# A change to a kernel

A Trainium2 kernel in Tile. Each change is traced through the code before it is run; then its result is given, and at the end why.

## The inputs

From the reference program:

~~~python
D_MODEL = 1024
BATCH = 1
SEQ = 256
DEPTH = 2
CHUNK = 64
N_MIXERS = 2
N_CONV_LAYERS = (DEPTH + 1) // 2
N_RET_LAYERS = DEPTH // 2
CONV_WIDTH = 31
RET_HEADS = 4
RET_QK_DIM = D_MODEL
RET_V_DIM = 2 * D_MODEL
RET_HEAD_QK = RET_QK_DIM // RET_HEADS
RET_HEAD_V = RET_V_DIM // RET_HEADS
ROPE_BASE = 10000.0
N_GROUPS = 4
EXPERTS_PER_GROUP = 8
N_EXPERTS = N_GROUPS * EXPERTS_PER_GROUP
TOP_K_IN_GROUP = 2
EXPERT_FF = D_MODEL // 2
DEEPNORM_ALPHA = (2.0 * DEPTH) ** 0.25
DEEPNORM_BETA = (8.0 * DEPTH) ** -0.25
LN_EPS = 1e-5
kernel_name = "hybrid_conv_retention_hmoe_deepnorm"
_drawn_inputs = setup_inputs
def setup_inputs(seed: int = 0) -> dict:
    key = jax.random.key(seed)
    ks = jax.random.split(key, 26)
    D, F = D_MODEL, EXPERT_FF
    nrm = jax.random.normal
    f32 = jnp.float32
    x = nrm(ks[0], (BATCH, SEQ, D), f32)
    offset = jax.random.randint(ks[1], (BATCH, 1), 0, 4096, dtype=jnp.int32)
    positions = (offset + jnp.arange(SEQ, dtype=jnp.int32)[None, :]).astype(jnp.int32)
    Lc, Lr = N_CONV_LAYERS, N_RET_LAYERS
    return {
        "x": x,
        "positions": positions,
        "conv_w_pw1": nrm(ks[2], (Lc, D, 2 * D), f32) * D ** -0.5,
        "conv_b_pw1": nrm(ks[3], (Lc, 2 * D), f32) * 0.02,
        "conv_w_dw": nrm(ks[4], (Lc, CONV_WIDTH, D), f32) * CONV_WIDTH ** -0.5,
        "conv_b_dw": nrm(ks[5], (Lc, D), f32) * 0.02,
        "conv_ln_g": 1.0 + 0.05 * nrm(ks[6], (Lc, D), f32),
        "conv_ln_b": nrm(ks[7], (Lc, D), f32) * 0.02,
        "conv_w_pw2": nrm(ks[8], (Lc, D, D), f32) * D ** -0.5 * DEEPNORM_BETA,
        "conv_b_pw2": nrm(ks[9], (Lc, D), f32) * 0.02,
        "ret_w_qkvg": nrm(ks[10], (Lr, D, 2 * RET_QK_DIM + 2 * RET_V_DIM), f32) * D ** -0.5,
        "ret_gn_g": 1.0 + 0.05 * nrm(ks[11], (Lr, RET_V_DIM), f32),
        "ret_gn_b": nrm(ks[12], (Lr, RET_V_DIM), f32) * 0.02,
        "ret_w_o": nrm(ks[13], (Lr, RET_V_DIM, D), f32) * RET_V_DIM ** -0.5 * DEEPNORM_BETA,
        "ln1_g": 1.0 + 0.05 * nrm(ks[14], (DEPTH, D), f32),
        "ln1_b": nrm(ks[15], (DEPTH, D), f32) * 0.02,
        "ln2_g": 1.0 + 0.05 * nrm(ks[16], (DEPTH, D), f32),
        "ln2_b": nrm(ks[17], (DEPTH, D), f32) * 0.02,
        "moe_w_grp": nrm(ks[18], (DEPTH, D, N_GROUPS), f32) * D ** -0.5,
        "moe_b_grp": nrm(ks[19], (DEPTH, N_GROUPS), f32) * 0.01,
        "moe_w_route": nrm(ks[20], (DEPTH, D, N_EXPERTS), f32) * D ** -0.5,
        "moe_b_route": nrm(ks[21], (DEPTH, N_EXPERTS), f32) * 0.01,
        "moe_w_gate": nrm(ks[22], (DEPTH, N_EXPERTS, D, F), f32) * D ** -0.5,
        "moe_w_up": nrm(ks[23], (DEPTH, N_EXPERTS, D, F), f32) * D ** -0.5,
        "moe_w_down": nrm(ks[24], (DEPTH, N_EXPERTS, F, D), f32) * F ** -0.5 * DEEPNORM_BETA,
    }
def setup_inputs(seed=0):
    import zlib
    import numpy as np
    out = dict(_drawn_inputs(seed))
    spreads = {}
    factors = {'conv_b_pw1': 5.773,
     'conv_b_dw': 4.317,
     'conv_ln_g': 3.234,
     'conv_ln_b': 6.319,
     'conv_b_pw2': 3.246,
     'ret_gn_g': 4.44,
     'ret_gn_b': 8.0,
     'moe_b_grp': 8.0,
     'moe_b_route': 6.7}
    for name, (base, spread) in spreads.items():
        noise = np.random.default_rng([zlib.crc32(name.encode()), seed]).standard_normal(out[name].shape)
        drawn = base * np.exp(spread * noise) if base else spread * noise
        out[name] = __import__('jax').numpy.asarray(drawn.astype(out[name].dtype))
    for name, factor in factors.items():
        out[name] = (out[name] * factor).astype(out[name].dtype)
    return out
~~~

## The kernel

This version passes the check below. Parts that the changes do not touch are left out, as marked.

~~~python
import math
from collections import deque
from contextlib import ExitStack
import concourse.bass as bass
import concourse.tile as tile
from concourse import mybir
from concourse.masks import make_identity
from concourse._compat import with_exitstack
F32 = mybir.dt.float32
F32R = mybir.dt.float32r
BF = mybir.dt.bfloat16
I32 = mybir.dt.int32
AF = mybir.ActivationFunctionType
OP = mybir.AluOpType
AX = mybir.AxisListType
P = 128
D = 1024
T = 256
KT = 8
DEPTH = 2
NE = 32
FF = 512
CAP = 64
CW = 31
NH = 4
VD = 2048
ALPHA = (2.0 * DEPTH) ** 0.25
EPS = 1e-5
RING = 10
YB = 2
NPOOL, NPE = 10, 3
NCC = 261
DKN = 384
class Weights:
    def __init__(self, nc, ringp, splitp, pieces):
        self.nc, self.ringp, self.splitp, self.pieces = nc, ringp, splitp, pieces
        self.loaded = 0
        self.tiles, self.parts = {}, {}
        self.order = [i for i, (_, sp) in enumerate(pieces) if sp]
        self.nsplit = 0
        self.at = 0
    def load(self, n=1):
        for _ in range(n):
            if self.loaded == len(self.pieces):
                return
            src = self.pieces[self.loaded][0]
            t = self.ringp.tile([P, 2048], F32, tag="ring", name=f"w{self.loaded}")
            v = t.rearrange("p (a b) -> p a b", a=src.shape[1])
            self.nc.sync.dma_start(v, src)
            self.tiles[self.loaded] = v
            self.loaded += 1
    def ahead(self, n):
        done = sum(1 for i in self.order[:self.nsplit] if i >= self.at)
        while done < n and self.nsplit < len(self.order) and self.order[self.nsplit] < self.loaded:
            i = self.order[self.nsplit]
            w = self.tiles.pop(i)
            hi = self.splitp.tile([P, 2048], F32R, tag="hi", name=f"h{i}").rearrange("p (a b) -> p a b", a=w.shape[1])
            lo = self.splitp.tile([P, 2048], F32R, tag="lo", name=f"l{i}").rearrange("p (a b) -> p a b", a=w.shape[1])
            self.nc.scalar.activation(hi, w, AF.Copy)
            self.nc.vector.tensor_tensor(lo, w, hi.bitcast(F32), op=OP.subtract)
            self.parts[i] = (hi, lo)
            self.nsplit += 1
            done += 1
            self.load()
    def take(self):
        i = self.at
        if self.pieces[i][1]:
            if i not in self.parts:
                self.ahead(1)
            self.at += 1
            self.ahead(1)
            return self.parts.pop(i)
        self.at += 1
        return self.tiles.pop(i)
def col_pieces(w, cols, rows, split):
    v = w.rearrange("(k p) f -> p k f", p=P)
    return [(v[:, 4 * r:4 * r + 4, 512 * c:512 * c + 512], split) for c, r in zip(cols, rows)]
@with_exitstack
def trunk(ctx, tc, a, out):
    nc = tc.nc
    ET = mybir.EngineType
    V, S, G, PE = nc.vector, nc.scalar, nc.gpsimd, nc.tensor
    ctx.enter_context(tc.manual_schedule(engines={ET.PE, ET.Activation, ET.DVE, ET.Pool}))
    consts = ctx.enter_context(tc.tile_pool(name="consts", bufs=1))
    ringp = ctx.enter_context(tc.tile_pool(name="ring", bufs=RING))
    splitp = ctx.enter_context(tc.tile_pool(name="split", bufs=2))
    small = ctx.enter_context(tc.tile_pool(name="small", bufs=2))
    handp = ctx.enter_context(tc.tile_pool(name="hand", bufs=4))
    psum = ctx.enter_context(tc.tile_pool(name="psum", bufs=2, space=bass.MemoryType.PSUM))
    def acc1(name):
        return psum.tile([P, 512], F32, tag="acc", name=name, bufs=4)
    def hand(name, dt):
        return handp.tile([P, 4, T], dt, tag="hd", name=name)
    def sm1(name, dt=F32):
        return psum.tile([P, 512], dt, tag="sm", name=name, bufs=4)
    pieces = []
    pw1 = a["conv_w_pw1"][0].rearrange("(k p) f -> p k f", p=P)
    for j in range(4):
        for g in (1, 0):
            pieces.append((pw1[:, :, g * D + j * 256:g * D + j * 256 + 256], False))
    pieces += col_pieces(a["conv_w_pw2"][0], [0, 1, 0, 1], [0, 0, 1, 1], True)
    def moe_pieces(L):
        wg = a["moe_w_gate"][L].rearrange("e (p k) f -> e p k f", k=KT)
        wu = a["moe_w_up"][L].rearrange("e (p k) f -> e p k f", k=KT)
        wd = a["moe_w_down"][L].rearrange("e (p k) f -> e p k f", k=4)
        o = []
        for e in range(NE + 1):
            if e < NE:
                for j in range(2):
                    o.append((wg[e, :, 4 * j:4 * j + 4, :], True))
                    o.append((wu[e, :, 4 * j:4 * j + 4, :], True))
            if e:
                for j in range(2):
                    o.append((wd[e - 1, :, 2 * j:2 * j + 2, :], False))
        return o
    pieces += moe_pieces(0)
    pieces += col_pieces(a["ret_w_qkvg"][0], [c for c in range(12) for _ in range(2)], [0, 1] * 12, True)
    pieces += col_pieces(a["ret_w_o"][0], [0, 1] * 4, [0, 0, 1, 1, 2, 2, 3, 3], True)
    pieces += moe_pieces(1)
    W = Weights(nc, ringp, splitp, pieces)
    cur = consts.tile([P, 2, D], F32, name="cur")
    cstk = ExitStack()
    cp = cstk.enter_context(tc.tile_pool(name="conv", bufs=1))
    pt = cp.tile([P, KT, 36], F32, name="pt")
    S.dma_start(pt, a["conv_par"])
    xT = cp.tile([P, KT, T], F32, tag="xTt", name="xT")
# ... lines 127 to 131 left out
    cc = consts.tile([P, NCC], F32, name="cc")
    nc.sync.dma_start(cc, a["cc"])
    wrt = consts.tile([P, DEPTH, KT, 36], F32, name="wrt")
    nc.sync.dma_start(wrt, a["router_w"])
    brt = consts.tile([36, DEPTH], F32, name="brt")
    nc.sync.dma_start(brt, a["router_b"])
    iota = cc[:, 0:256]
    slot = cc[:, 256:257]
    invf = cc[:, 257:258]
    W.load(RING - 4)
    ident = consts.tile([P, P], F32, name="ident")
    make_identity(nc, ident)
    identb = consts.tile([P, P], BF, name="identb")
    G.tensor_copy(identb, ident)
    onesb = consts.tile([P, P], BF, name="onesb")
    G.memset(onesb, 1.0)
    onesf = consts.tile([P, P], F32, name="onesf")
    G.memset(onesf, 1.0)
    epsc = consts.tile([P, 1], F32, name="epsc")
    G.memset(epsc, EPS)
    hpi = consts.tile([P, 1], F32, name="hpi")
    G.memset(hpi, math.pi / 2)
    triub = consts.tile([P, P], BF, name="triub")
    cosT = consts.tile([P, T], F32, name="cosT")
    sinT = consts.tile([P, T], F32, name="sinT")
    def row_bcast(src, n):
        return bass.AP(tensor=src.tensor, offset=src.offset, ap=[[0, P], [1, n]])
    def load_ln(pool, which, L, tag="ln"):
        t = pool.tile([P, 2, D], F32, tag=tag, name=f"{which}{L}")
        nc.sync.dma_start(t[:, 0], row_bcast(a[which + "_g"][L], D))
        nc.sync.dma_start(t[:, 1], row_bcast(a[which + "_b"][L], D))
        return t[:, 0], t[:, 1]
    def layer_norm(tt, halves, g, b, name):
        st = small.tile([P, 2, 6], F32, tag="bst", name=name + "st")
        for n in range(2):
            V.bn_stats(st[:, n], halves[n])
        mv = small.tile([P, 2], F32, tag="mv", name=name + "mv")
        V.bn_aggr(mv, st)
        std = small.tile([P, 1], F32, tag="std", name=name + "sd")
# ... lines 171 to 174 left out
        r = small.tile([P, 1], F32, tag="rst", name=name + "r")
        V.reciprocal(r, std)
        V.scalar_tensor_tensor(cur[:, tt], cur[:, tt], r, b, op0=OP.mult, op1=OP.add)
    def transposes(tt, evac, perm=False):
        v = cur[:, tt].rearrange("t (p k) -> t k p", k=KT) if perm else cur[:, tt].rearrange("t (k p) -> t k p", p=P)
        for q in range(2):
            ps = sm1(f"tr{tt}{q}").rearrange("p (a b) -> p a b", a=4)
            for k in range(4):
                PE.transpose(ps[:, k], v[:, q * 4 + k], ident)
            evac(ps, tt, q)
    def rotary_tables(rp):
        if True:
            big = rp.tile([P, 2, D], F32, tag="ln", name="rot")
            big = big.rearrange("p a (b t) -> p (a b) t", t=T)
            pi = big[:, 0:2].rearrange("p a t -> p (a t)").bitcast(I32).rearrange("p (t two) -> p t two", two=2)
            src = a["positions"][0]
            nc.gpsimd.dma_start(pi, bass.AP(tensor=src.tensor, offset=src.offset, ap=[[0, P], [1, T]]).bitcast(I32).rearrange("p (t two) -> p t two", two=2))
            ang = big[:, 2]
            nc.gpsimd.tensor_copy(ang, pi[:, :, 0])
            nc.gpsimd.tensor_scalar(ang, ang, invf, None, op0=OP.mult)
            two_pi = 2.0 * math.pi
            import numpy as np
            def top(v, bits):
                m, ex = math.frexp(v)
                return math.ldexp(math.floor(m * 2.0 ** bits) / 2.0 ** bits, ex)
            c1 = top(two_pi, 12)
            c2 = top(two_pi - c1, 12)
            c3 = top(two_pi - c1 - c2, 12)
            c4 = float(np.float32(two_pi - c1 - c2 - c3))
            mag = 1.5 * 2.0 ** 23
            k = big[:, 3]
            tmp = big[:, 4]
            def rnd(o, i, m):
                nc.gpsimd.tensor_scalar(o, i, m, None, op0=OP.add)
                nc.gpsimd.tensor_scalar(o, o, m, None, op0=OP.subtract)
            def sub(part, c):
                nc.gpsimd.tensor_scalar(tmp, part, c, None, op0=OP.mult)
                nc.gpsimd.tensor_tensor(ang, ang, tmp, op=OP.subtract)
            nc.gpsimd.tensor_scalar(k, ang, 1.0 / two_pi, None, op0=OP.mult)
            rnd(k, k, mag)
            ka = big[:, 5]
            kb = big[:, 6]
            rnd(ka, k, mag * 2.0 ** 20)
            nc.gpsimd.tensor_tensor(k, k, ka, op=OP.subtract)
            rnd(kb, k, mag * 2.0 ** 10)
            nc.gpsimd.tensor_tensor(k, k, kb, op=OP.subtract)
            for part, c in ((ka, c1), (kb, c1), (ka, c2), (k, c1), (kb, c2), (ka, c3), (k, c2), (kb, c3),
                            (ka, c4), (k, c3), (kb, c4)):
                sub(part, c)
            nc.gpsimd.tensor_scalar(k, ang, 1.0 / two_pi, None, op0=OP.mult)
            rnd(k, k, mag)
            for c in (c1, c2, c3):
                sub(k, c)
            lim = 3.1415925
            nc.gpsimd.tensor_scalar(ang, ang, lim, -lim, op0=OP.min, op1=OP.max)
            def finish():
                nc.scalar.activation(sinT, ang, AF.Sin)
                nc.scalar.activation(tmp, ang, AF.Abs)
                nc.scalar.activation(cosT, tmp, AF.Sin, bias=hpi, scale=-1.0)
            return finish
    mark = {}
    def conv(front):
        bp2 = cp.tile([P, D], F32, name="bp2")
        nc.sync.dma_start(bp2, row_bcast(a["conv_b_pw2"][0], D))
        lg, lb = load_ln(cp, "ln1", 0)
        h = cp.tile([P, KT, T + CW - 1], F32, name="h")
        G.memset(h[:, :, 0:CW - 1], 0.0)
        cv = cp.tile([P, KT, T], F32, name="cv")
        shift = cp.tile([P, T], F32, name="shift")
        taps = list(range(CW))
        t_pe, t_po, t_dv = taps[:NPE], taps[NPE:NPE + NPOOL], taps[NPE + NPOOL:]
        dgs, sums, gps, ws = {}, {}, {}, {}
        stat = sm1("stat")
        def tap(c, k):
            return h[:, c, k:k + T], pt[:, c, k:k + 1]
        def diags(c):
            dgs[c] = cp.tile([P, NPE, P], F32, tag="dg", name=f"dg{c}", bufs=2)
            for i, k in enumerate(t_pe):
                S.activation(dgs[c][:, i], ident, AF.Copy, scale=pt[:, c, k:k + 1])
        def pointwise(c):
            j, ci = divmod(c, 2)
            if ci == 0:
                ws[j] = (W.take(), W.take())
            ps = sm1(f"pw1_{c}").rearrange("p (a b) -> p a b", a=2)
            for gi, w in ((1, ws[j][0]), (0, ws[j][1])):
                for kt in range(KT):
                    PE.matmul(ps[:, gi], w[:, kt, ci * P:(ci + 1) * P], xT[:, kt], start=kt == 0, stop=kt == KT - 1)
            if ci == 1:
                W.load(2)
            sg = cp.tile([P, T], F32, tag="sg", name=f"sg{c}", bufs=2)
            S.activation(sg, ps[:, 1], AF.Sigmoid, bias=pt[:, c, 35:36])
            V.scalar_tensor_tensor(h[:, c, CW - 1:], ps[:, 0], pt[:, c, 34:35], sg, op0=OP.add, op1=OP.mult)
        def side_taps(c):
            t = [cp.tile([P, T], F32, tag="gp", name=f"gp{c}", bufs=2)]
            for i, k in enumerate(t_po):
                src, wk = tap(c, k)
                if i:
                    t.append(cp.tile([P, T], F32, tag="gt", name=f"gt{c}_{k}", bufs=3))
                S.activation(t[-1], src, AF.Copy, scale=wk)
                if i:
                    G.tensor_tensor(t[0], t[0], t[-1], op=OP.add)
            gps[c] = t[0]
            sums[c] = (acc1(f"dwa{c}"), acc1(f"dwb{c}"))
            for i, k in enumerate(t_pe):
                PE.matmul(sums[c][0][:, :T], dgs[c][:, i], tap(c, k)[0], start=i == 0, stop=i == NPE - 1)
        def main_taps(c):
            for i, k in enumerate(t_dv):
                src, wk = tap(c, k)
                o = sums[c][1 - i % 2][:, :T]
                if i == 0:
                    V.tensor_scalar(o, src, wk, pt[:, c, 31:32], op0=OP.mult, op1=OP.add)
                else:
                    V.scalar_tensor_tensor(o, src, wk, o, op0=OP.mult, op1=OP.add)
        def merge(c):
            V.tensor_tensor(cv[:, c], sums[c][1][:, :T], gps[c], op=OP.add)
            V.tensor_tensor(cv[:, c], sums[c][0][:, :T], cv[:, c], op=OP.add)
            if c == 0:
                ps = sm1("shiftp")
                PE.matmul(ps[:, :T], onesf, cv[:, 0], start=True, stop=True)
                S.activation(shift, ps[:, :T], AF.Copy, scale=1.0 / P)
                V.tensor_tensor(cv[:, 0], cv[:, 0], shift, op=OP.subtract)
            sq = cp.tile([P, T], F32, tag="sq", name=f"sq{c}", bufs=2)
            S.activation(sq, cv[:, c], AF.Square)
            for tt in range(2):
                for i, src in enumerate((cv[:, c], sq)):
                    at = tt * 2 + i
                    PE.matmul(stat[:, at:at + 1], src[:, tt * P:(tt + 1) * P], onesf[:, 0:1],
                              start=c == 0 and at == 0, stop=c == KT - 1, skip_group_check=True)
        for c in range(KT + 2):
            if c < KT:
                diags(c)
                pointwise(c)
            if 1 <= c <= KT:
                if c > 1:
                    merge(c - 2)
                    G.tensor_tensor(gps[c - 1], gps[c - 1], shift, op=OP.subtract)
                main_taps(c - 1)
            if c < KT:
                side_taps(c)
            if c == 3:
                for tt in range(2):
                    S.activation(cur[:, tt], cur[:, tt], AF.Copy, scale=ALPHA)
                    G.tensor_tensor(cur[:, tt], cur[:, tt], bp2, op=OP.add)
            if c == 2:
                V.tensor_scalar(triub, iota[:, 0:P], cc[:, 258:259], None, op0=OP.is_gt)
        W.ahead(2)
        merge(KT - 1)
        accs = [[acc1(f"pw2_{tt}{n}") for n in range(2)] for tt in range(2)]
        for tt in range(2):
            for n in range(2):
                PE.matmul(accs[tt][n], ident, cur[:, tt, n * 512:(n + 1) * 512], start=True, stop=False)
        st = small.tile([P, 2, 2], F32, tag="cst", name="cst")
        S.activation(st, stat[:, 0:4].rearrange("p (a b) -> p a b", a=2), AF.Copy, scale=1.0 / D)
        var = small.tile([P, 2, 2], F32, tag="cst", name="cvar")
        V.tensor_tensor(var[:, :, 0], st[:, :, 0], st[:, :, 0], op=OP.mult)
        V.tensor_tensor(var[:, :, 1], st[:, :, 1], var[:, :, 0], op=OP.subtract)
        S.activation(var[:, :, 1], var[:, :, 1], AF.Sqrt, bias=epsc)
        V.reciprocal(st[:, :, 1], var[:, :, 1])
        V.tensor_tensor(st[:, :, 0], st[:, :, 0], st[:, :, 1], op=OP.mult)
        dg = cp.tile([P, 2, 2, P], F32, name="dgs")
        rows = sm1("rows").rearrange("p (i t) -> p i t", i=2)
        for i in (1, 0):
            for tt in range(2):
                V.tensor_scalar(dg[:, i, tt], ident, st[:, tt, i:i + 1], None, op0=OP.mult)
                PE.matmul(rows[:, i, tt * P:(tt + 1) * P], onesf, dg[:, i, tt], start=True, stop=True)
        sh = cp.tile([P, KT, T], F32R, tag="xTt", name="sh")
        sl = cp.tile([P, KT, T], F32R, name="sl")
        for q in range(4):
            s = slice(q * 2, q * 2 + 2)
            for i, op in ((1, OP.mult), (0, OP.subtract)):
                V.tensor_tensor(cv[:, s], cv[:, s], rows[:, None, i].to_broadcast([P, 2, T]), op=op)
            for c in (2 * q, 2 * q + 1):
                S.activation(cv[:, c], cv[:, c], AF.Silu, bias=pt[:, c, 33:34], scale=pt[:, c, 32:33])
            if q:
                parts(cv, sh, sl, q - 1)
        parts(cv, sh, sl, 3)
        project(lambda kt: sh[:, kt], lambda kt: sl[:, kt], 2, accs)
        for tt in range(2):
            layer_norm(tt, accs[tt], lg, lb, f"lnc{tt}")
            front(tt)
        cstk.close()
    def parts(cv, sh, sl, q):
        s = slice(q * 2, q * 2 + 2)
        V.tensor_copy(sh[:, s], cv[:, s])
        V.tensor_tensor(sl[:, s], cv[:, s], sh[:, s].bitcast(F32), op=OP.subtract)
    def project(sh, sl, nk, accs, before=None):
        for kq in range(nk):
            if before:
                before(kq)
            for n in range(2):
                hi, lo = W.take()
                for tt in range(2):
                    ts = slice(tt * P, (tt + 1) * P)
                    o = accs[tt][n]
                    for k in range(4):
                        kt = kq * 4 + k
                        l = kt == nk * 4 - 1
                        PE.matmul(o, sh(kt)[:, ts], hi[:, k], start=False, stop=False)
                        PE.matmul(o, sh(kt)[:, ts], lo[:, k], start=False, stop=False)
                        PE.matmul(o, sl(kt)[:, ts], hi[:, k], start=False, stop=l)
    def ret_front():
        x = [[hand(f"x{p}{q}", F32R) for q in range(2)] for p in "hl"]
        def evac(ps, tt, q):
            ts = slice(tt * P, (tt + 1) * P)
            S.activation(x[0][q][:, :, ts], ps, AF.Copy)
            V.tensor_tensor(x[1][q][:, :, ts], ps, x[0][q][:, :, ts].bitcast(F32), op=OP.subtract)
        def front(tt):
            transposes(tt, evac)
        mark["x"] = x
        return front
    def retention(front):
        x = mark["x"]
        def xh(kt):
            return x[0][kt // 4][:, kt % 4]
        def xl(kt):
            return x[1][kt // 4][:, kt % 4]
        with tc.tile_pool(name="ret", bufs=1) as rp:
            for tt in range(2):
                G.tensor_scalar(cur[:, tt], cur[:, tt], ALPHA, None, op0=OP.mult)
            qk = rp.tile([P, 2, KT, T], F32, tag="yb", name="qk")
            vv = rp.tile([P, 2, VD], F32, tag="vv", name="vv")
            gg = rp.tile([P, 2, VD], F32, name="gg")
            dms = {}
            def qk_chunk(c):
# ... lines 399 to 410 left out
                for i in range(2):
                    v, o = ps[i], qk[:, c // 2, (c % 2) * 4 + 2 * i:(c % 2) * 4 + 2 * i + 2]
                    t1 = rp.tile([P, 2, T], F32, tag="on", bufs=2, name=f"ro{c}{i}")
# ... lines 414 to 417 left out
            def vg_half(ps, half):
                hi, lo = W.take()
                for k in range(4):
                    kt = half * 4 + k
                    for tt in range(2):
                        ts = slice(tt * P, (tt + 1) * P)
                        PE.matmul(ps[tt], xh(kt)[:, ts], hi[:, k], start=kt == 0, stop=False)
                        PE.matmul(ps[tt], xh(kt)[:, ts], lo[:, k], start=False, stop=False)
                        PE.matmul(ps[tt], xl(kt)[:, ts], hi[:, k], start=False, stop=kt == KT - 1)
            def vg_evac(ps, c, dst):
                cs = slice((c % 4) * 512, (c % 4) * 512 + 512)
                for tt in range(2):
                    S.activation(dst[:, tt, cs], ps[tt], AF.Silu if c >= 8 else AF.Copy)
            def scores(h):
                dm = rp.tile([P, DKN], F32, tag="dm", name=f"dm{h}", bufs=2)
                nc.sync.dma_start(dm, a["decay"][h])
                p = rp.tile([P, DKN], F32, tag="pT", name=f"pT{h}", bufs=2)
# ... lines 435 to 443 left out
            def attend(h, p):
                hs = slice(h * 512, (h + 1) * 512)
                on = []
                for it in range(2):
# ... lines 448 to 451 left out
                    st = small.tile([P, 6], F32, tag="ost", name=f"ost{h}{it}")
                    V.bn_stats(st, po)
                    mv = small.tile([P, 2], F32, tag="mv", name=f"omv{h}{it}")
                    V.bn_aggr(mv, st)
                    std = small.tile([P, 1], F32, tag="std", name=f"osd{h}{it}")
                    S.activation(std, mv[:, 1:2], AF.Sqrt, bias=epsc)
                    r = small.tile([P, 1], F32, tag="rst", name=f"or{h}{it}")
                    V.reciprocal(r, std)
                    o = rp.tile([P, 512], F32, tag="on", name=f"on{h}{it}", bufs=2)
# ... lines 461 to 463 left out
            def finish(h, on):
                hs = slice(h * 512, (h + 1) * 512)
                gng = rp.tile([P, 512], F32, tag="gng", name=f"gng{h}", bufs=1)
                gnb = rp.tile([P, 512], F32, tag="gnb", name=f"gnb{h}", bufs=1)
                nc.sync.dma_start(gng, row_bcast(a["ret_gn_g"][0, hs], 512))
                nc.sync.dma_start(gnb, row_bcast(a["ret_gn_b"][0, hs], 512))
                for tt in range(2):
                    y = on[tt]
                    V.tensor_tensor(y, y, gng, op=OP.mult)
                    V.tensor_tensor(y, y, gnb, op=OP.add)
                    V.tensor_tensor(gg[:, tt, hs], y, gg[:, tt, hs], op=OP.mult)
# ... lines 475 to 493 left out
            yl = rp.tile([P, 2 * KT, T], F32R, tag="yb", name="yl")
            def y_tiles(h):
                for tt in range(2):
                    ps = sm1(f"yt{h}{tt}").rearrange("p (a b) -> p a b", a=4)
                    for k in range(4):
                        PE.transpose(ps[:, k], gg[:, tt, (h * 4 + k) * P:(h * 4 + k + 1) * P], ident)
                    oh = yh[h][:, :, tt * P:(tt + 1) * P]
                    ol = yl[:, h * 4:h * 4 + 4, tt * P:(tt + 1) * P]
                    S.activation(oh, ps, AF.Copy)
                    V.tensor_tensor(ol, ps, oh.bitcast(F32), op=OP.subtract)
# ... lines 504 to 508 left out
            def before(kq):
                if kq < 3:
                    y_tiles(kq + 1)
# ... lines 512 to 515 left out
    def moe_front(L):
        xT = [hand(f"xr{L}{q}", F32) for q in range(2)]
        lgT = consts.tile([36, T], F32, tag="lgT", name=f"lgT{L}")
        lgp = sm1("lg")[:, 0:72].rearrange("p (a b) -> p a b", a=2)
        def evac(ps, tt, q):
            o = xT[q][:, :, tt * P:(tt + 1) * P]
            if q:
                V.tensor_copy(o, ps)
            else:
                S.activation(o, ps, AF.Copy)
        def front(tt):
            transposes(tt, evac, perm=True)
            ts = slice(tt * P, (tt + 1) * P)
            ps = sm1(f"lgT{tt}")
            for kt in range(KT):
                PE.matmul(ps[:36, :P], wrt[:, L, kt], xT[kt // 4][:, kt % 4, ts], start=kt == 0, stop=kt == KT - 1)
            S.activation(lgT[:, ts], ps[:36, :P], AF.Identity, bias=brt[:, L:L + 1])
            PE.transpose(lgp[:, tt], lgT[:, ts], ident[:36, :36])
        mark["lg"] = lgp
        return front
    def moe(L, next_front):
        lgp = mark["lg"]
        with tc.tile_pool(name=f"moe{L}", bufs=1) as mp:
            x1h = mp.tile([P, 2, KT, P], F32R, name="x1h")
            x1l = mp.tile([P, 2, KT, P], F32R, name="x1l")
            comb = mp.tile([P, 2, NE], F32, name="comb")
            posm = mp.tile([P, 2, NE], F32, name="posm")
            posT = mp.tile([NE, T], BF, name="posT")
            flag = mp.tile([1, 1], I32, name="flag")
            with tc.tile_pool(name=f"exp{L}", bufs=1) as ep, tc.tile_pool(name=f"route{L}", bufs=1) as rp:
# ... lines 546 to 563 left out
    def route(L, rp, lgp, comb, posm, posT, flag):
        lg = rp.tile([P, 2, 36], F32, name="lg")
        V.tensor_copy(lg, lgp)
        def t2(n, name):
            return rp.tile([P, 2, n], F32, name=name) if n > 1 else rp.tile([P, 2], F32, name=name)
        def bc(x, n):
            return x[:, :, None].to_broadcast([P, 2, n])
        def first_max(x, n, name):
            m = t2(1, name + "m")
            V.tensor_reduce(m, x, op=OP.max, axis=AX.X)
            eq = t2(n, name + "e")
            V.tensor_tensor(eq, x, bc(m, n), op=OP.is_equal)
            V.scalar_tensor_tensor(eq, eq, -64.0, iota[:, None, :n].to_broadcast([P, 2, n]), op0=OP.mult, op1=OP.add)
            f = t2(1, name + "f")
            V.tensor_reduce(f, eq, op=OP.min, axis=AX.X)
            V.tensor_tensor(eq, eq, bc(f, n), op=OP.is_equal)
            return m, eq
        gm, goh = first_max(lg[:, :, 0:4], 4, "g")
        V.tensor_scalar(goh, goh, 1.0e30, -1.0e30, op0=OP.mult, op1=OP.add)
        gs = t2(4, "gs")
        V.tensor_tensor(gs, lg[:, :, 0:4], bc(gm, 4), op=OP.subtract)
        S.activation(gs, gs, AF.Exp)
        me = t2(32, "me")
        V.tensor_tensor(me.rearrange("p t (g e) -> p t g e", g=4), lg[:, :, 4:36].rearrange("p t (g e) -> p t g e", g=4),
                        goh[:, :, :, None].to_broadcast([P, 2, 4, 8]), op=OP.add)
        m1, oh1 = first_max(me, 32, "a")
        V.scalar_tensor_tensor(me, oh1, -2.0e30, me, op0=OP.mult, op1=OP.add)
        m2, oh2 = first_max(me, 32, "b")
        V.tensor_tensor(m2, m2, m1, op=OP.subtract)
        ex = t2(1, "ex")
        S.activation(ex, m2, AF.Exp)
        mb = rp.tile([P, 2, NE], BF, name="maskb")
        V.tensor_tensor(mb, oh1, oh2, op=OP.add)
        mask = t2(32, "mask")
        V.tensor_tensor(mask, oh1, oh2, op=OP.add)
        pp = sm1("pos")[:, 0:64].rearrange("p (a b) -> p a b", a=2)
        PE.matmul(pp[:, 0], triub, mb[:, 0], start=True, stop=True)
        PE.matmul(pp[:, 1], onesb, mb[:, 0], start=True, stop=False)
        PE.matmul(pp[:, 1], triub, mb[:, 1], start=False, stop=True)
        pg = t2(1, "pg")
        V.tensor_reduce(pg, gs, op=OP.add, axis=AX.X)
        V.reciprocal(pg, pg)
        V.scalar_tensor_tensor(posm, pp, 1.0, mask, op0=OP.add, op1=OP.mult)
        V.tensor_scalar(posm, posm, 1.0, None, op0=OP.subtract)
        def rest():
            g1 = t2(1, "g1")
            V.tensor_scalar(g1, ex, 1.0, None, op0=OP.add)
            V.reciprocal(g1, g1)
            V.tensor_tensor(g1, g1, pg, op=OP.mult)
# ... lines 613 to 616 left out
            posb = rp.tile([P, 2, NE], BF, name="posb")
            V.tensor_copy(posb, posm)
            pt = sm1("posT", BF)
            for tt in range(2):
                PE.transpose(pt[:NE, tt * P:(tt + 1) * P], posb[:, tt], identb)
            V.tensor_copy(posT, pt[:NE, :T])
            over = rp.tile([P, 2, NE], BF, name="over")
            V.tensor_scalar(over, posm, float(CAP), None, op0=OP.is_ge)
            fp = sm1("flag")
            PE.matmul(fp[:1, 0:64], onesb[:, 0:1], over.rearrange("p a b -> p (a b)"), start=True, stop=True)
            ff = rp.tile([1, 1], F32, name="ff")
            V.tensor_reduce(ff, fp[:1, 0:64], op=OP.add, axis=AX.X)
            V.tensor_copy(flag, ff)
        mark["rest"] = rest
    def experts(L, ep, x1h, x1l, comb, posm, posT, mp):
        xg, gsl, hs, s0, ys, ohs = {}, {}, {}, {}, {}, {}
        def one_hots(pr):
            o = ep.tile([P, 2, 2, CAP], F32R, tag="oh", name=f"oh{pr}", bufs=2)
            V.tensor_tensor(o, iota[:, None, None, :CAP].to_broadcast([P, 2, 2, CAP]),
                            posm[:, :, 2 * pr:2 * pr + 2, None].to_broadcast([P, 2, 2, CAP]), op=OP.is_equal)
            ohs[pr] = o
        def gather(pr):
            o = ohs[pr]
            x = ep.tile([P, KT, 2, 2 * CAP], F32R, tag="xg", name=f"xg{pr}", bufs=2)
            for q in range(4):
                ps = sm1(f"gp{pr}{q}").rearrange("p (k e h c) -> p k e h c", k=2, e=2, h=2)
                for k in range(2):
                    for h, src in enumerate((x1h, x1l)):
                        for tt in range(2):
                            PE.matmul(ps[:, k, :, h], src[:, tt, q * 2 + k], o[:, tt], start=tt == 0, stop=tt == 1)
                S.activation(x[:, q * 2:q * 2 + 2], ps.rearrange("p k e h c -> p k e (h c)"), AF.Copy)
            xg[pr] = x
        def slot_gates(pr):
            e, o = 2 * pr, ohs[pr]
            gp = sm1(f"gs{pr}")
            for j in range(2):
                for tt in range(2):
                    PE.matmul(gp[:CAP, j:j + 1], o[:, tt, j].bitcast(F32), comb[:, tt, e + j:e + j + 1],
                              start=tt == 0, stop=tt == 1)
            g = ep.tile([CAP, 2], F32, tag="gsl", name=f"gsl{pr}", bufs=2)
            V.tensor_copy(g, gp[:CAP, 0:2])
            gsl[pr] = g
        def gate_up(e):
            x = xg[e // 2]
            ps = [acc1(f"gu{e}{m}") for m in range(2)]
            for j in range(2):
                for m in range(2):
                    hi, lo = W.take()
                    for k in range(4):
                        kt = j * 4 + k
                        l = x[:, kt, e % 2]
                        PE.matmul(ps[m], l, hi[:, k], start=kt == 0, stop=False)
                        PE.matmul(ps[m], l, lo[:, k], start=False, stop=kt == KT - 1)
            gl = ep.tile([CAP, 2, 512], F32, tag="gl", name=f"gl{e}")
            gu = ep.tile([CAP, 2, 512], F32, tag="gu", name=f"gus{e}")
            for m in range(2):
                S.activation(gl[:, m], ps[m][CAP:P], AF.Copy)
                V.tensor_tensor(gu[:, m], ps[m][0:CAP], gl[:, m], op=OP.add)
            S.activation(gl[:, 0], gu[:, 0], AF.Silu)
            h = ep.tile([CAP, 4, P], F32, tag="h", name=f"h{e}")
            V.scalar_tensor_tensor(h.rearrange("s k p -> s p k"), gl[:, 0].rearrange("s (p k) -> s p k", k=4),
                                   gsl[e // 2][:, e % 2:e % 2 + 1], gu[:, 1].rearrange("s (p k) -> s p k", k=4),
                                   op0=OP.mult, op1=OP.mult)
            hs[e] = h
            W.ahead(2)
        def turn(e):
            h = hs[e]
            p = sm1(f"hT{e}")[:, 0:256].rearrange("p (k c) -> p k c", k=4)
            for k in range(4):
                PE.transpose(p[:, k], h[:, k], ident[:CAP, :CAP])
            hs[e] = ep.tile([P, 4, CAP], F32, tag="h32", name=f"h32{e}", bufs=2)
            S.activation(hs[e], p, AF.Copy)
        def down(e):
            h, pr, j = hs.pop(e), e // 2, e % 2
            if j == 0:
                ys[pr] = [acc1(f"y{pr}{n}") for n in range(2)]
            for q in range(2):
                w = W.take()
                for k in range(2):
                    kt = q * 2 + k
                    for n in range(2):
                        PE.matmul(ys[pr][n][j * CAP:(j + 1) * CAP], h[:, kt], w[:, k, n * 512:(n + 1) * 512],
                                  start=kt == 0, stop=kt == 3)
                W.load()
        def spread(pr):
            sp = sm1(f"sp{pr}")
            for j in range(2):
                e = 2 * pr + j
                PE.matmul(sp[j * CAP:(j + 1) * CAP, :T], identb[:NE, e:e + 1].to_broadcast([NE, CAP]), posT,
                          start=True, stop=True)
            s = ep.tile([P, T], F32R, tag="s0", name=f"s0{pr}", bufs=2)
            V.tensor_scalar(s, sp[:, :T], slot, None, op0=OP.is_equal)
            yh, yl = [hand(f"y{p}{pr}", F32R).rearrange("p a t -> p (a t)").rearrange("p (n c) -> p n c", n=2) for p in "hl"]
            for n in range(2):
                S.activation(yh[:, n], ys[pr][n], AF.Copy)
                V.tensor_tensor(yl[:, n], ys[pr][n], yh[:, n].bitcast(F32), op=OP.subtract)
            s0[pr], ys[pr] = s, (yh, yl)
        def scatter(pr):
            for tt in range(2):
                for n in range(2):
                    ps = sm1(f"sc{pr}{tt}{n}")
                    for i in range(2):
                        PE.matmul(ps, s0[pr][:, tt * P:(tt + 1) * P], ys[pr][i][:, n], start=i == 0, stop=i == 1)
                    o = cur[:, tt, n * 512:(n + 1) * 512]
                    V.tensor_tensor(o, ps, o, op=OP.add)
        one_hots(0)
        gather(0)
        W.ahead(2)
        mark["rest"]()
        for e in range(NE + 1):
            if e < NE:
                if e == 0:
                    slot_gates(0)
                gate_up(e)
            if e >= 3 and e % 2:
                scatter((e - 3) // 2)
            if e:
                down(e - 1)
                if e % 2 == 0:
                    spread(e // 2 - 1)
            if e % 2 == 0 and e + 2 < NE:
                one_hots(e // 2 + 1)
                gather(e // 2 + 1)
                slot_gates(e // 2 + 1)
            if e < NE:
                turn(e)
            if L == 0 and e == 4:
                mark["rot"] = rotary_tables(mp)
            if L == 0 and e == 10:
                mark["rot"]()
        scatter(NE // 2 - 1)
    def overflow(L, x1h, x1l, comb, posm):
        wg = a["moe_w_gate"][L].rearrange("e (p k) f -> e p k f", k=KT)
        wu = a["moe_w_up"][L].rearrange("e (p k) f -> e p k f", k=KT)
        wd = a["moe_w_down"][L].rearrange("e (p k) f -> e p k f", k=4)
        x32 = [x1h.bitcast(F32), x1l.bitcast(F32)]
        with tc.tile_pool(name=f"ov{L}", bufs=1) as op:
            with tc.For_i(0, NE) as e:
                es = bass.ds(e, 1)
                pe = op.tile([P, 2], F32, name="pe")
                nc.vector.tensor_copy(pe, posm[:, :, es].rearrange("p a b -> p (a b)"))
                ce = op.tile([P, 2], F32, name="ce")
                nc.vector.tensor_copy(ce, comb[:, :, es].rearrange("p a b -> p (a b)"))
                for r in range(1, T // CAP):
                    o = op.tile([P, 2, CAP], F32, tag="o", name=f"o{r}")
                    nc.vector.tensor_tensor(o, iota[:, None, r * CAP:(r + 1) * CAP].to_broadcast([P, 2, CAP]),
                                            pe[:, :, None].to_broadcast([P, 2, CAP]), op=OP.is_equal)
                    xg = op.tile([P, KT, CAP], F32, tag="xg", name=f"xg{r}")
                    ps = sm1(f"og{r}").rearrange("p (k c) -> p k c", k=KT)
                    for kt in range(KT):
                        for i in range(4):
                            nc.tensor.matmul(ps[:, kt], x32[i // 2][:, i % 2, kt], o[:, i % 2], start=i == 0, stop=i == 3)
                    nc.vector.tensor_copy(xg, ps)
                    gp = sm1(f"ogs{r}")
                    for tt in range(2):
                        nc.tensor.matmul(gp[:CAP, 0:1], o[:, tt], ce[:, tt:tt + 1], start=tt == 0, stop=tt == 1)
                    g = op.tile([CAP, 1], F32, tag="g", name=f"g{r}")
# ... lines 774 to 777 left out
                    s = op.tile([CAP, T], F32, tag="s", name=f"s{r}")
                    nc.vector.tensor_copy(s, pt[:CAP, :T])
                    gu = [acc1(f"ogu{r}{m}") for m in range(2)]
                    for m, wsrc in enumerate((wg, wu)):
                        for kt in range(KT):
                            w = op.tile([P, 512], F32, tag="w", name=f"w{r}{m}{kt}", bufs=2)
                            nc.sync.dma_start(w, wsrc[es, :, kt, :].rearrange("o p f -> (o p) f"))
                            nc.tensor.matmul(gu[m][:CAP], xg[:, kt], w, start=kt == 0, stop=kt == KT - 1)
                    sg = op.tile([CAP, 512], F32, tag="sg", name=f"sg{r}")
                    nc.scalar.activation(sg, gu[0][:CAP], AF.Silu)
                    h = op.tile([CAP, 4, P], F32, tag="h", name=f"h{r}")
                    nc.vector.scalar_tensor_tensor(h.rearrange("s k p -> s p k"), sg.rearrange("s (p k) -> s p k", k=4), g,
                                                   gu[1][:CAP].rearrange("s (p k) -> s p k", k=4),
                                                   op0=OP.mult, op1=OP.mult)
                    pt = sm1(f"oh{r}")[:, 0:256].rearrange("p (k c) -> p k c", k=4)
                    for k in range(4):
                        nc.tensor.transpose(pt[:, k], h[:, k], ident[:CAP, :CAP])
                    ht = op.tile([P, 4, CAP], F32, tag="ht", name=f"ht{r}")
                    nc.vector.tensor_copy(ht, pt)
                    y = [acc1(f"oy{r}{n}") for n in range(2)]
                    for n in range(2):
                        for kt in range(4):
                            w = op.tile([P, 512], F32, tag="w", name=f"wd{r}{n}{kt}", bufs=2)
                            nc.sync.dma_start(w, wd[es, :, kt, n * 512:(n + 1) * 512].rearrange("o p f -> (o p) f"))
                            nc.tensor.matmul(y[n][:CAP], ht[:, kt], w, start=kt == 0, stop=kt == 3)
                    ysb = op.tile([CAP, 2, 512], F32, tag="y", name=f"y{r}")
# ... lines 804 to 811 left out
    def out_front():
        def front(tt):
            nc.sync.dma_start(out[0, tt * P:(tt + 1) * P, :], cur[:, tt])
        return front
# ... lines 816 to 821 left out
    cc = np.zeros((P, NCC), np.float32)
# ... lines 823 to 848 left out
_INS = ["x", "positions", "conv_w_pw1", "conv_w_pw2", "conv_b_pw2", "ret_w_qkvg", "ret_gn_g", "ret_gn_b", "ret_w_o",
        "ln1_g", "ln1_b", "ln2_g", "ln2_b", "moe_w_gate", "moe_w_up", "moe_w_down"]
def kernel(**inputs):
# ... lines 852 to 856 left out
    for n, v in _layout(inputs).items():
# ... lines 858 to 860 left out
        aps[n] = nc.dram_tensor(f"in_{n}_dram", v.shape, mybir.dt.from_np(v.dtype), kind="ExternalInput").ap()
    out = nc.dram_tensor("out_0_dram", (1, T, D), F32, kind="ExternalOutput").ap()
# ... lines 863 to 867 left out
~~~

## The check

Each version is built for the chip and then run in the instruction-level simulator with its race detector on. The run must end, and the outputs must be finite and agree with the reference within bounds. A version can fail by a data race, a semaphore race, a deadlock, NaN or inf, wrong values, a read of memory that it has not written, or a refusal by the build. The simulator fills memory that was never written with NaN and refuses most reads of bytes that still belong to an earlier tile. Tile gives a tile its slot at its first write; tiles of one tag take their slots in the order in which the code first writes them, while other ready work may be reordered; a deadlock over slots is found when the kernel is built.

## Change 1, to the kernel above

~~~diff
--- before.py
+++ after.py
@@ -105,12 +105,11 @@
         wd = a["moe_w_down"][L].rearrange("e (p k) f -> e p k f", k=4)
         o = []
         for e in range(NE + 1):
-            if e < NE:
-                for j in range(2):
+            for j in range(2):
+                if e < NE:
                     o.append((wg[e, :, 4 * j:4 * j + 4, :], True))
                     o.append((wu[e, :, 4 * j:4 * j + 4, :], True))
-            if e:
-                for j in range(2):
+                if e:
                     o.append((wd[e - 1, :, 2 * j:2 * j + 2, :], False))
         return o
     pieces += moe_pieces(0)
@@ -243,7 +242,7 @@
         shift = cp.tile([P, T], F32, name="shift")
         taps = list(range(CW))
         t_pe, t_po, t_dv = taps[:NPE], taps[NPE:NPE + NPOOL], taps[NPE + NPOOL:]
-        dgs, sums, gps, ws = {}, {}, {}, {}
+        dgs, sums, gps, ws, sqs, pws = {}, {}, {}, {}, {}, {}
         stat = sm1("stat")
         def tap(c, k):
             return h[:, c, k:k + T], pt[:, c, k:k + 1]
@@ -259,28 +258,37 @@
             for gi, w in ((1, ws[j][0]), (0, ws[j][1])):
                 for kt in range(KT):
                     PE.matmul(ps[:, gi], w[:, kt, ci * P:(ci + 1) * P], xT[:, kt], start=kt == 0, stop=kt == KT - 1)
+                    if gi and kt == 3 and c:
+                        pe_taps(c - 1)
             if ci == 1:
                 W.load(2)
+            sums[c] = (acc1(f"dwa{c}"), acc1(f"dwb{c}"))
+            pws[c] = ps
+        def gated(c):
+            ps = pws.pop(c)
             sg = cp.tile([P, T], F32, tag="sg", name=f"sg{c}", bufs=2)
             S.activation(sg, ps[:, 1], AF.Sigmoid, bias=pt[:, c, 35:36])
             V.scalar_tensor_tensor(h[:, c, CW - 1:], ps[:, 0], pt[:, c, 34:35], sg, op0=OP.add, op1=OP.mult)
+        def pe_taps(c):
+            for i, k in enumerate(t_pe):
+                PE.matmul(sums[c][0][:, :T], dgs[c][:, i], tap(c, k)[0], start=i == 0, stop=i == NPE - 1,
+                          skip_group_check=True)
         def side_taps(c):
             t = [cp.tile([P, T], F32, tag="gp", name=f"gp{c}", bufs=2)]
             for i, k in enumerate(t_po):
                 src, wk = tap(c, k)
                 if i:
-                    t.append(cp.tile([P, T], F32, tag="gt", name=f"gt{c}_{k}", bufs=3))
+                    t.append(cp.tile([P, T], F32, tag="gt", name=f"gt{c}_{k}", bufs=5))
                 S.activation(t[-1], src, AF.Copy, scale=wk)
                 if i:
                     G.tensor_tensor(t[0], t[0], t[-1], op=OP.add)
+            if c:
+                G.tensor_tensor(t[0], t[0], shift, op=OP.subtract)
             gps[c] = t[0]
-            sums[c] = (acc1(f"dwa{c}"), acc1(f"dwb{c}"))
-            for i, k in enumerate(t_pe):
-                PE.matmul(sums[c][0][:, :T], dgs[c][:, i], tap(c, k)[0], start=i == 0, stop=i == NPE - 1)
         def main_taps(c):
             for i, k in enumerate(t_dv):
                 src, wk = tap(c, k)
-                o = sums[c][1 - i % 2][:, :T]
+                o = sums[c][1 if i < 2 else 1 - i % 2][:, :T]
                 if i == 0:
                     V.tensor_scalar(o, src, wk, pt[:, c, 31:32], op0=OP.mult, op1=OP.add)
                 else:
@@ -293,32 +301,39 @@
                 PE.matmul(ps[:, :T], onesf, cv[:, 0], start=True, stop=True)
                 S.activation(shift, ps[:, :T], AF.Copy, scale=1.0 / P)
                 V.tensor_tensor(cv[:, 0], cv[:, 0], shift, op=OP.subtract)
-            sq = cp.tile([P, T], F32, tag="sq", name=f"sq{c}", bufs=2)
-            S.activation(sq, cv[:, c], AF.Square)
+            sqs[c] = cp.tile([P, T], F32, tag="sq", name=f"sq{c}", bufs=2)
+            S.activation(sqs[c], cv[:, c], AF.Square)
+        def stats(c):
             for tt in range(2):
-                for i, src in enumerate((cv[:, c], sq)):
+                for i, src in enumerate((cv[:, c], sqs[c])):
                     at = tt * 2 + i
                     PE.matmul(stat[:, at:at + 1], src[:, tt * P:(tt + 1) * P], onesf[:, 0:1],
                               start=c == 0 and at == 0, stop=c == KT - 1, skip_group_check=True)
-        for c in range(KT + 2):
+        diags(0)
+        V.tensor_scalar(triub, iota[:, 0:P], cc[:, 258:259], None, op0=OP.is_gt)
+        for c in range(KT + 1):
             if c < KT:
-                diags(c)
                 pointwise(c)
-            if 1 <= c <= KT:
-                if c > 1:
-                    merge(c - 2)
-                    G.tensor_tensor(gps[c - 1], gps[c - 1], shift, op=OP.subtract)
+            else:
+                pe_taps(c - 1)
+                W.ahead(2)
+            if c > 1:
+                stats(c - 2)
+            if c:
                 main_taps(c - 1)
+            if c < KT:
+                gated(c)
+                if c + 1 < KT:
+                    diags(c + 1)
+            if c:
+                merge(c - 1)
             if c < KT:
                 side_taps(c)
             if c == 3:
                 for tt in range(2):
                     S.activation(cur[:, tt], cur[:, tt], AF.Copy, scale=ALPHA)
                     G.tensor_tensor(cur[:, tt], cur[:, tt], bp2, op=OP.add)
-            if c == 2:
-                V.tensor_scalar(triub, iota[:, 0:P], cc[:, 258:259], None, op0=OP.is_gt)
-        W.ahead(2)
-        merge(KT - 1)
+        stats(KT - 1)
         accs = [[acc1(f"pw2_{tt}{n}") for n in range(2)] for tt in range(2)]
         for tt in range(2):
             for n in range(2):
@@ -629,7 +644,7 @@
             V.tensor_copy(flag, ff)
         mark["rest"] = rest
     def experts(L, ep, x1h, x1l, comb, posm, posT, mp):
-        xg, gsl, hs, s0, ys, ohs = {}, {}, {}, {}, {}, {}
+        xg, gsl, hs, s0, ys, ohs, gus, wds = {}, {}, {}, {}, {}, {}, {}, {}
         def one_hots(pr):
             o = ep.tile([P, 2, 2, CAP], F32R, tag="oh", name=f"oh{pr}", bufs=2)
             V.tensor_tensor(o, iota[:, None, None, :CAP].to_broadcast([P, 2, 2, CAP]),
@@ -656,24 +671,28 @@
             g = ep.tile([CAP, 2], F32, tag="gsl", name=f"gsl{pr}", bufs=2)
             V.tensor_copy(g, gp[:CAP, 0:2])
             gsl[pr] = g
-        def gate_up(e):
-            x = xg[e // 2]
-            ps = [acc1(f"gu{e}{m}") for m in range(2)]
-            for j in range(2):
-                for m in range(2):
-                    hi, lo = W.take()
-                    for k in range(4):
-                        kt = j * 4 + k
-                        l = x[:, kt, e % 2]
-                        PE.matmul(ps[m], l, hi[:, k], start=kt == 0, stop=False)
-                        PE.matmul(ps[m], l, lo[:, k], start=False, stop=kt == KT - 1)
+        def gate_up(e, i):
+            j, m = divmod(i, 2)
+            if i == 0:
+                gus[e] = [acc1(f"gu{e}{m}") for m in range(2)]
+            hi, lo = W.take()
+            for k in range(4):
+                kt = j * 4 + k
+                l = xg[e // 2][:, kt, e % 2]
+                PE.matmul(gus[e][m], l, hi[:, k], start=kt == 0, stop=False)
+                PE.matmul(gus[e][m], l, lo[:, k], start=False, stop=kt == KT - 1)
+            if i < 3:
+                W.ahead(2)
+        def hidden(e):
+            ps = gus.pop(e)
             gl = ep.tile([CAP, 2, 512], F32, tag="gl", name=f"gl{e}")
             gu = ep.tile([CAP, 2, 512], F32, tag="gu", name=f"gus{e}")
             for m in range(2):
                 S.activation(gl[:, m], ps[m][CAP:P], AF.Copy)
                 V.tensor_tensor(gu[:, m], ps[m][0:CAP], gl[:, m], op=OP.add)
+            W.ahead(2)
             S.activation(gl[:, 0], gu[:, 0], AF.Silu)
-            h = ep.tile([CAP, 4, P], F32, tag="h", name=f"h{e}")
+            h = ep.tile([CAP, 4, P], F32, tag="h", name=f"h{e}", bufs=2)
             V.scalar_tensor_tensor(h.rearrange("s k p -> s p k"), gl[:, 0].rearrange("s (p k) -> s p k", k=4),
                                    gsl[e // 2][:, e % 2:e % 2 + 1], gu[:, 1].rearrange("s (p k) -> s p k", k=4),
                                    op0=OP.mult, op1=OP.mult)
@@ -686,18 +705,19 @@
                 PE.transpose(p[:, k], h[:, k], ident[:CAP, :CAP])
             hs[e] = ep.tile([P, 4, CAP], F32, tag="h32", name=f"h32{e}", bufs=2)
             S.activation(hs[e], p, AF.Copy)
-        def down(e):
-            h, pr, j = hs.pop(e), e // 2, e % 2
-            if j == 0:
+        def down(e, kt):
+            pr, j = e // 2, e % 2
+            if j == 0 and kt == 0:
                 ys[pr] = [acc1(f"y{pr}{n}") for n in range(2)]
-            for q in range(2):
-                w = W.take()
-                for k in range(2):
-                    kt = q * 2 + k
-                    for n in range(2):
-                        PE.matmul(ys[pr][n][j * CAP:(j + 1) * CAP], h[:, kt], w[:, k, n * 512:(n + 1) * 512],
-                                  start=kt == 0, stop=kt == 3)
+            if kt % 2 == 0:
+                wds[e] = W.take()
+            for n in range(2):
+                PE.matmul(ys[pr][n][j * CAP:(j + 1) * CAP], hs[e][:, kt], wds[e][:, kt % 2, n * 512:(n + 1) * 512],
+                          start=kt == 0, stop=kt == 3)
+            if kt % 2:
                 W.load()
+            if kt == 3:
+                hs.pop(e)
         def spread(pr):
             sp = sm1(f"sp{pr}")
             for j in range(2):
@@ -722,29 +742,44 @@
         one_hots(0)
         gather(0)
         W.ahead(2)
+        W.ahead(2)
         mark["rest"]()
-        for e in range(NE + 1):
+        slot_gates(0)
+        one_hots(1)
+        for e in range(NE + 2):
             if e < NE:
-                if e == 0:
-                    slot_gates(0)
-                gate_up(e)
-            if e >= 3 and e % 2:
+                gate_up(e, 0)
+            if e >= 2:
+                down(e - 2, 3)
+                if e % 2:
+                    spread((e - 3) // 2)
+            if 1 <= e <= NE:
+                turn(e - 1)
+            if e < NE:
+                gate_up(e, 1)
+            if 1 <= e <= NE:
+                down(e - 1, 0)
+            if e < NE:
+                gate_up(e, 2)
+            if e % 2 and e >= 3:
                 scatter((e - 3) // 2)
-            if e:
-                down(e - 1)
-                if e % 2 == 0:
-                    spread(e // 2 - 1)
+            if 1 <= e <= NE:
+                down(e - 1, 1)
+            if e < NE:
+                gate_up(e, 3)
+                hidden(e)
+            if 1 <= e <= NE:
+                down(e - 1, 2)
             if e % 2 == 0 and e + 2 < NE:
-                one_hots(e // 2 + 1)
-                gather(e // 2 + 1)
-                slot_gates(e // 2 + 1)
-            if e < NE:
-                turn(e)
+                pr = e // 2 + 1
+                gather(pr)
+                slot_gates(pr)
+                if 2 * pr + 2 < NE:
+                    one_hots(pr + 1)
             if L == 0 and e == 4:
                 mark["rot"] = rotary_tables(mp)
             if L == 0 and e == 10:
                 mark["rot"]()
-        scatter(NE // 2 - 1)
     def overflow(L, x1h, x1l, comb, posm):
         wg = a["moe_w_gate"][L].rearrange("e (p k) f -> e p k f", k=KT)
         wu = a["moe_w_up"][L].rearrange("e (p k) f -> e p k f", k=KT)
~~~

### Trace

1. Hunks, in diff order.
   - `moe_pieces`: the `wd` pieces are interleaved after each `wg`/`wu` pair (ring order).
   - `conv` dicts: `sqs` and `pws` are added.
   - `pointwise`: `pe_taps(c - 1)` runs inside the first matmul group; `sums` (tag "acc") is made here; sigmoid and gating move to `gated`.
   - `side_taps`: "gt" goes from 3 to 5 bufs, and the shift subtraction moves in.
   - `main_taps`: i=1 now writes sums index 1.
   - `merge`/`stats` are split, and the conv loop is reordered (tags dg, sq, gp, sm, acc).
   - `experts`: `gate_up(e, i)`, `hidden(e)` and `down(e, kt)`; tag "h" gets 2 bufs; the loop runs to NE+1.

2. Does take order equal piece order? For middle e the pieces are wg0, wu0, wd(e-1)0, wg1, wu1, wd(e-1)1.
   - The loop takes `gate_up(e,0)` wg0, `gate_up(e,1)` wu0, `down(e-1,0)` wd0, `gate_up(e,2)` wg1, `gate_up(e,3)` wu1 and `down(e-1,2)` wd1. With `j, m = divmod(i, 2)`, i=1 is j=0, m=1 (up) and i=2 is j=1, m=0 (gate).
   - `down(e-2,3)` and `down(e-1,1)` take nothing.
   - e=0 has no wd piece and no `down`. At e=32 only wd(31)0 and wd(31)1 remain, taken by `down(31,0)` and `down(31,2)`. e=33 takes nothing. The orders match.

3. Can the ring (10 slots) or the split pool (2 per tag) wedge?
   - A split piece is read by its two split instructions, then `self.load()` follows.
   - A wd piece is taken at kt even, last read at kt odd, and `W.load()` comes after that read. wd1 is held from `down(e-1,2)` to `down(e-1,3)` one trip later. Loads in between only replace pieces already split, so at most ten ring tiles are live in code order, and `loaded` trails its former value by at most one.
   - For hi/lo, two parts stand ready before a take. `take` does `at += 1`, and `ahead(1)` finds one remaining, so it adds nothing. The matmuls are emitted, and only then does `W.ahead(2)` write a third part, into a slot whose readers are already emitted.
   - For i=3 the refill is inside `hidden`, also after the matmuls. The doubled `W.ahead(2)` before `rest` finds done=2 and does nothing.

4. Conv, first trips.
   - Before the loop, `diags(0)` writes dg0.
   - c=0: pointwise(0), `gated(0)` writes h[:,0], `diags(1)`, `side_taps(0)` with no shift.
   - c=1: pointwise(1) emits `pe_taps(0)`, reading dg0 and h[:,0], both written. Then `main_taps(0)`, `gated(1)`, `diags(2)` (dg0's readers are already emitted), `merge(0)` writing `shift`, and `side_taps(1)` subtracting it. The reader of `shift` follows its writer.
   - c=2: `pe_taps(1)`, `stats(0)`, `main_taps(1)`, and so on.

5. Conv, last trips.
   - c=7 makes no diags(8). c=8 runs `pe_taps(7)` with dg7 from c=6, then stats(6), main_taps(7), merge(7). `stats(7)` follows the loop with stop=True.
   - Each channel's gp is corrected once for c=1..7, and channel 0 through `cv[:, 0]`, as before.
   - sq(c-2) is read by `stats(c-2)` before `merge(c-1)` writes the next one. gp(c-1) is read by `merge(c-1)` before `side_taps(c)`.

6. Tap sums: 18 taps go to `t_dv`. i=0,1,2 go to index 1, i=3 to 0, i=4 to 1, i=5 to 0. Index 1 is initialised at i=0 with the bias. Index 0 is first touched by Vector at i=3, after `pe_taps` started it with `start=i == 0`. Each tap is added once. Every Vector instruction has at most one PSUM tensor input, as the Trainium skill's PSUM page requires.

7. Could `pe_taps` inside an open pw1 group destroy its partial sum? The PSUM page says a first matmul clears bits over its own bank and quadrants only. dwa is an "acc" tile and pw1 an "sm" tile, and two live tiles do not share a bank. The pw1 bits survive.
   - The two halves of the pw1 bank still run one after the other, gi=1 closing before gi=0.
   - Conv acc tiles: dwa(c-1) and dwb(c-1) are born and merged within trip c, so two are live. The four `accs` come after `merge(7)`.
   - sm tiles: stat, pw1_c and, once, shiftp, under four.

8. Experts, PSUM acc tiles (4). gu{e}0 and gu{e}1 live from `gate_up(e,0/1)` to `hidden(e)`.
   - ys[0] is first written at e=1 by `down(0,0)` and read last by `spread(0)` at e=3, after `down(1,3)`. ys[1] is first written at e=3 by `down(2,0)`, which comes after that spread. So two plus two fill exactly four.
   - At the end, `down(31,3)`, `spread(15)` and `scatter(15)` all fall in e=33; e=3,5,...,33 gives pairs 0..15 once each.
   - Group states: `down(0,3)` closes partitions 0-63 at e=2 before `down(1,0)` starts 64-127, which are separate quadrants anyway.

9. Experts, names and SBUF tags.
   - `hidden(e)` writes h{e}; `turn(e)` in trip e+1 reads it and rebinds `hs[e]` to h32. `down(e,0..2)` run in e+1 and `down(e,3)` in e+2, before `turn(e+1)`. `hs.pop(e)` is at kt==3 only. `wds[e]` at kt=3 is still wd1.
   - oh: 0 and 1 are written before the loop, and `slot_gates(0)` precedes `one_hots(1)`. At e=0, gather(1) and slot_gates(1) precede one_hots(2), which reuses oh0's slot. The last is pr=14, making 15, and e=28 gathers 15.
   - xg(pr) is written at the end of e=2pr-2, while only xg(pr-1) is needed. gsl is the same.
   - `comb` and `posT` come from `rest()`, emitted before `slot_gates(0)` and any spread. hand tiles yh/yl live only from spread to scatter in one trip.

10. Space, conv phase, in bytes per partition, padding to 32.
   - consts 16512, ring 81920, split 32768, small 448, hand 16384: 148032.
   - conv: pt 1152, xTt 8192, bp2 4096, ln 8192, h 9152, cv 8192, shift 1024, dg 3072, sg 2048, gp 2048, gt 5120, sq 2048, dgs 2048, sl 8192: 64576.
   - Total 212608, against about 212800. It fits with about 200 bytes left, provided that the left-out lines 127 to 131 add no tile; those lines cannot be judged.

11. Space, MoE phase. mp: x1h and x1l 16384, comb/posm/posT/flag about 1056, the 8192 "ln" tile: about 25.6K bytes. exp: oh 2048, xg 16384, gsl 64, gl and gus 8192, h 4096, h32 2048, s0 2048: 34880. The printed route tiles make roughly 2100. The sum is about 210.6K bytes (thousands), under about 212800 by some 2K.

12. Is there a cross-engine cycle? Four compute engines keep code order, and in steps 3 to 9 every slot's previous reader is emitted before its next first writer. `turn(e-1)` on TensorE waits for `hidden(e-1)`, emitted a trip earlier. `W.ahead(2)` inside `hidden` waits for matmuls already emitted. Code order is therefore a valid order of execution.

13. Weighing: no ordering, index or lifetime fault was found. The riskiest new access is `pe_taps(c - 1)` inside pointwise(c), closed by `diags(c + 1)` and `gated(c)` in earlier trips and by the separate acc bank. The largest remaining doubt is the margin of about 200 bytes in conv. The forecast is that the version passes.

Verdict before the run: it passes the check (chance of passing: 87 in 100).

### Result

The version passed the check.

## Why change 1 passed

A near version read memory that it had not written, or went out of bounds:

~~~text
RuntimeError: Attempt to read data for psum tensor dwa0_168 (id: 4) accessed memory that's uninitialized
~~~

From that version to this one:

~~~diff
--- before.py
+++ after.py
@@ -243,5 +243,5 @@
         taps = list(range(CW))
         t_pe, t_po, t_dv = taps[:NPE], taps[NPE:NPE + NPOOL], taps[NPE + NPOOL:]
-        dgs, sums, gps, ws, sqs = {}, {}, {}, {}, {}
+        dgs, sums, gps, ws, sqs, pws = {}, {}, {}, {}, {}, {}
         stat = sm1("stat")
         def tap(c, k):
@@ -263,8 +263,11 @@
             if ci == 1:
                 W.load(2)
+            sums[c] = (acc1(f"dwa{c}"), acc1(f"dwb{c}"))
+            pws[c] = ps
+        def gated(c):
+            ps = pws.pop(c)
             sg = cp.tile([P, T], F32, tag="sg", name=f"sg{c}", bufs=2)
             S.activation(sg, ps[:, 1], AF.Sigmoid, bias=pt[:, c, 35:36])
             V.scalar_tensor_tensor(h[:, c, CW - 1:], ps[:, 0], pt[:, c, 34:35], sg, op0=OP.add, op1=OP.mult)
-            sums[c] = (acc1(f"dwa{c}"), acc1(f"dwb{c}"))
         def pe_taps(c):
             for i, k in enumerate(t_pe):
@@ -308,23 +311,27 @@
                               start=c == 0 and at == 0, stop=c == KT - 1, skip_group_check=True)
         diags(0)
-        for c in range(KT):
-            pointwise(c)
-            if c + 1 < KT:
-                diags(c + 1)
+        V.tensor_scalar(triub, iota[:, 0:P], cc[:, 258:259], None, op0=OP.is_gt)
+        for c in range(KT + 1):
+            if c < KT:
+                pointwise(c)
+            else:
+                pe_taps(c - 1)
+                W.ahead(2)
+            if c > 1:
+                stats(c - 2)
+            if c:
+                main_taps(c - 1)
+            if c < KT:
+                gated(c)
+                if c + 1 < KT:
+                    diags(c + 1)
             if c:
                 merge(c - 1)
-            side_taps(c)
-            main_taps(c)
-            if c:
-                stats(c - 1)
-            if c == 0:
-                V.tensor_scalar(triub, iota[:, 0:P], cc[:, 258:259], None, op0=OP.is_gt)
+            if c < KT:
+                side_taps(c)
             if c == 3:
                 for tt in range(2):
                     S.activation(cur[:, tt], cur[:, tt], AF.Copy, scale=ALPHA)
                     G.tensor_tensor(cur[:, tt], cur[:, tt], bp2, op=OP.add)
-        pe_taps(KT - 1)
-        W.ahead(2)
-        merge(KT - 1)
         stats(KT - 1)
         accs = [[acc1(f"pw2_{tt}{n}") for n in range(2)] for tt in range(2)]
~~~

Change 1 could most easily have broken at the tap sums. `pe_taps(c - 1)` now runs inside `pointwise(c)`, one trip after `side_taps(c - 1)`, yet `main_taps` adds into the same bank. Of its 18 taps, i=0, 1 and 2 use index 1, and i=3 is the first to read and write `sums[c][0]`. That bank has a value only after the three matmuls of `pe_taps`, the first with `start=i == 0`.

The near version called `main_taps(c)` in trip c, while `pe_taps(c)` came only in trip c+1 (or after the loop for channel 7). In trip 0 Vector therefore read `dwa0` before any matmul had written it, and the message names that tensor as "uninitialized". The instruction is not named; i=3 of `main_taps(0)` is the likely reader.

In the passing version `pointwise(c)` or, in the last trip, `pe_taps(c - 1)` precedes `if c: main_taps(c - 1)`, so the dependency is recorded as write, then read. The rule comes from the message and from code order. The old kernel was protected because `side_taps(c)` held the matmuls and came a trip before `main_taps(c)`. The pw1 group that `pe_taps` interrupts survives because a first matmul clears bits only in its own bank, as the Trainium skill's PSUM page says.

On a chip. No chip run of this version is shown, and a pass in the simulator leaves that open.

The trace in hindsight. The forecast was right. Step 4 decided it, with step 6: it placed `pe_taps(0)` in `pointwise(1)` ahead of `main_taps(0)`, and step 6 recounted 18 taps with i=3 as the first touch of index 0. The recounts agree: 212608 bytes in the conv phase, about 200 short of about 212800, and about 210.6K in the MoE phase. The pass settles the doubt about left-out lines 127 to 131, as far as the build's space goes. Steps 10 and 11 rested partly on those unseen lines.

To carry over. When the matmuls that start a PSUM sum are moved to a later loop trip, check by hand for the first and last trips that each Vector instruction adding into that bank is still written after them in the code.
